# A change to a kernel

A Trainium2 kernel in Tile for eight cores. Each change is traced through the code before it is run; then its result is given, and at the end why.

## The inputs

From the reference program:

~~~python
D_MODEL = 1024
BATCH = 1
SEQ = 512
DEPTH = 1
GRID_W = 64
CTX_LEN = 256
HEAD_DIM = 64
N_HEADS = 16
N_KV_HEADS = 4
GROUP = N_HEADS // N_KV_HEADS
ATTN_W = N_HEADS * HEAD_DIM
KV_W = N_KV_HEADS * HEAD_DIM
WINDOW = 128
ATTN_BLOCK = 128
ATTN_SCALE = HEAD_DIM ** -0.5
ROPE_BASE = 10000.0
ROPE_PAIRS = HEAD_DIM // 4
POOL_WINDOWS = (2, 4, 8, 16)
N_POOL_GROUPS = len(POOL_WINDOWS)
POOL_W = D_MODEL
POOL_GROUP_W = POOL_W // N_POOL_GROUPS
IN_W = ATTN_W + 2 * KV_W + POOL_W + 2 * D_MODEL
SPLIT_POINTS = (ATTN_W, ATTN_W + KV_W, ATTN_W + 2 * KV_W,
                ATTN_W + 2 * KV_W + POOL_W, ATTN_W + 2 * KV_W + POOL_W + D_MODEL)
N_EXPERTS = 32
TOP_K = 4
D_FF = D_MODEL
SWIGLU_ALPHA = 1.702
SWIGLU_LIMIT = 7.0
EXPERT_BLOCK = 128
NORM_EPS = 1e-5
NEG_INF = -1e30
kernel_name = 'hybrid_dit_gqa_pool_moe_block'
_drawn_inputs = setup_float32
def setup_float32(seed: int = 0) -> dict:
    key = jax.random.key(0)
    ks = jax.random.split(key, 24)
    def nrm(k, shape, scale):
        return jax.random.normal(k, shape, jnp.float32) * scale
    D = D_MODEL
    return {
        'x': nrm(ks[0], (BATCH, SEQ, D), 1.0),
        'c': nrm(ks[1], (BATCH, D), 1.0),
        'ctx': nrm(ks[2], (BATCH, CTX_LEN, D), 1.0),
        'c_ctx': nrm(ks[3], (D,), 1.0),
        'w_ada': nrm(ks[4], (DEPTH, D, 6 * D), 0.5 * D ** -0.5),
        'b_ada': nrm(ks[5], (DEPTH, 6 * D), 0.02),
        'norm1_g': 1.0 + nrm(ks[6], (DEPTH, D), 0.02),
        'norm2_g': 1.0 + nrm(ks[7], (DEPTH, D), 0.02),
        'w_in': nrm(ks[8], (DEPTH, D, IN_W), D ** -0.5),
        'b_in': nrm(ks[9], (DEPTH, IN_W), 0.02),
        'attn_sink': nrm(ks[10], (DEPTH, N_HEADS), 0.5),
        'w_pool': nrm(ks[11], (DEPTH, N_POOL_GROUPS, POOL_GROUP_W, POOL_GROUP_W), POOL_GROUP_W ** -0.5),
        'pool_scale': 1.0 + nrm(ks[12], (DEPTH, POOL_W), 0.02),
        'w_attn_br': nrm(ks[13], (DEPTH, ATTN_W, D), ATTN_W ** -0.5),
        'w_pool_br': nrm(ks[14], (DEPTH, POOL_W, D), POOL_W ** -0.5),
        'w_out': nrm(ks[15], (DEPTH, D, D), D ** -0.5),
        'w_router': nrm(ks[16], (DEPTH, D, N_EXPERTS), D ** -0.5),
        'b_router': nrm(ks[17], (DEPTH, N_EXPERTS), 0.01),
        'w_gu': nrm(ks[18], (DEPTH, N_EXPERTS, D, 2 * D_FF), D ** -0.5),
        'b_gu': nrm(ks[19], (DEPTH, N_EXPERTS, 2 * D_FF), 0.02),
        'w_down': nrm(ks[20], (DEPTH, N_EXPERTS, D_FF, D), D_FF ** -0.5),
        'b_down': nrm(ks[21], (DEPTH, N_EXPERTS, D), 0.02),
        'final_g': 1.0 + nrm(ks[22], (D,), 0.02),
    }
def setup_float32(seed=0):
    import zlib
    import numpy as np
    out = dict(_drawn_inputs(seed))
    spreads = {}
    factors = {'ctx': 3.335,
     'norm1_g': 8.0,
     'norm2_g': 19.682,
     'b_in': 6.552,
     'attn_sink': 8.0,
     'pool_scale': 7.963,
     'b_router': 48.84,
     'b_gu': 42.091,
     'b_down': 64.0,
     'final_g': 8.326}
    for name, (base, spread) in spreads.items():
        noise = np.random.default_rng([zlib.crc32(name.encode()), seed]).standard_normal(out[name].shape)
        drawn = base * np.exp(spread * noise) if base else spread * noise
        out[name] = __import__('jax').numpy.asarray(drawn.astype(out[name].dtype))
    for name, factor in factors.items():
        out[name] = (out[name] * factor).astype(out[name].dtype)
    return out
def setup_inputs():
    return {k: jnp.asarray(v).astype(jnp.bfloat16) for k, v in setup_float32(0).items()}
~~~

## The kernel

This version passes the check below. Parts that the changes do not touch are left out, as marked.

~~~python
import numpy as np
import ml_dtypes
import concourse.bass as bass
import concourse.tile as tile
from concourse import mybir
bf = mybir.dt.bfloat16
f32 = mybir.dt.float32
AF = mybir.ActivationFunctionType
ALU = mybir.AluOpType
AX = mybir.AxisListType
CORES8 = ("core_a", "core_b", "hbm")
D = 1024
SEQ = 512
C = 96
NE = 4
SCALE = 64.0 ** -0.5
EPS = 1e-5
WINDOW_NS = 2000
def input_shard_spec():
    return {
        "w_attn_br": (None, None, CORES8),
        "w_pool_br": (None, None, CORES8),
# ... lines 23 to 31 left out
def _consts():
# ... lines 33 to 55 left out
    iota = np.tile(np.arange(C, dtype=np.float32)[None, :], (n, 1))
# ... lines 57 to 59 left out
    for g, w in enumerate((2, 4, 8, 16)):
        h = w // 2
        B = np.zeros((SEQ, SEQ), np.float64)
# ... lines 63 to 66 left out
        BT = B.T
# ... lines 68 to 72 left out
def kernel(tc, ins, outs):
    nc = tc.nc
    V, S, G, T = nc.vector, nc.scalar, nc.gpsimd, nc.tensor
# ... lines 76 to 80 left out
    GROUPS = [list(range(8))]
    SYNC = mybir.DependencyInfo(mybir.DependencyClass.Sync, mybir.DependencyReason.DATA)
    with (
        tc.tile_pool(name="per", bufs=1) as per,
        tc.tile_pool(name="ring", bufs=6) as ring,
        tc.tile_pool(name="ps", bufs=4, space=bass.MemoryType.PSUM) as ps,
        tc.tile_pool(name="ps2", bufs=2, space=bass.MemoryType.PSUM) as ps2,
    ):
        def bank(shape, dt=f32):
            return ps.tile(shape, dt, tag="b", name="b")
        def rsqrt(o, v, tmp):
            yi = o.bitcast(mybir.dt.int32)
            V.tensor_scalar(yi, v.bitcast(mybir.dt.int32), 1, None, ALU.arith_shift_right)
            V.tensor_scalar(yi, yi, -1.0, 1597463007.0, ALU.mult, ALU.add)
            for _ in range(2):
                V.scalar_tensor_tensor(tmp, o, -0.5, o, ALU.mult, ALU.mult)
                V.tensor_tensor(tmp, tmp, v, ALU.mult)
                V.scalar_tensor_tensor(o, tmp, 1.5, o, ALU.add, ALU.mult)
        def bank2(shape, dt=f32):
            return ps2.tile(shape, dt, tag="b2", name="b2")
        CA = per.tile([128, 128 * 5 + C], bf, name="CA")
        ident, ones, ML, MR, US = (CA[:, i * 128:(i + 1) * 128] for i in range(5))
        IOTA = CA[:, 640:640 + C]
        am_all = per.tile([128, 16, 512], bf, name="am_all")
        attn_all, merged_all = am_all[:, 0:8, :], am_all[:, 8:16, :]
        pool_all = per.tile([128, 8, 512], bf, name="pool_all")
        out_all = am_all[0:64].rearrange("p (r h) f -> p r (h f)", h=2)
        modA = per.tile([128, 8, 2, 2], f32, name="modA")
        modB = per.tile([128, 8, 4], f32, name="modB")
        st_all = per.tile([128, 8, 132], f32, name="st_all")
        x1_all = per.tile([128, 8, 64], f32, name="x1_all")
        cols = per.tile([128, 73], f32, name="cols")
        bgu = per.tile([128, 64], f32, name="bgu")
        bdn = per.tile([4, 1024], bf, name="bdn")
        x1T = per.tile([128, 512], f32, name="x1T")
        PW = per.tile([C, NE, 512], bf, name="PW")
        xg = per.tile([128, NE, 8, C], bf, name="xg")
        modx = per.tile([128, 4, 8], f32, name="modx")
        wq = []
        def chained_load(out, in_, ns):
            d = nc.sync.dma_start(out=out, in_=in_)
            after = 0
            for prev, pns in reversed(wq):
                if after >= WINDOW_NS:
                    tc.add_manual_dep(d.ins, prev.ins.name, SYNC, reason="stream window")
                    break
                after += pns
            wq.append((d, ns))
            return d
        nch = [0]
        late_pool = [None]
        def chunk(shape):
            i = nch[0]
            nch[0] += 1
            pool = ring if i < 6 or 14 <= i < 20 else late_pool[0]
            return pool.tile(shape, bf, tag="w", name="w")
        def load_gu(e, qs):
            wg = ins["w_gu"][0, e].rearrange("(k p) f -> p k f", p=128)
            gu = []
            for q in qs:
                w = chunk([128, 2, 2048])
                for h in range(2):
                    for z in range(2):
                        chained_load(w[:, h, z * 1024:(z + 1) * 1024], wg[:, 2 * q + h, z * 1024:(z + 1) * 1024], 795)
                gu.append(w)
            return gu
        def load_dn(e):
            wd = ins["w_down"][0, e].rearrange("(k p) f -> p k f", p=128)
            dn = []
            for q in range(2):
                w = chunk([128, 4, 1024])
                for h in range(4):
                    chained_load(w[:, h, :], wd[:, 4 * q + h, :], 795)
                dn.append(w)
            return dn
        def load_expert(e):
            gu = load_gu(e, range(4))
            return gu, load_dn(e)
# ... lines 159 to 163 left out
        with cc_cm as cc:
            sm = cc.sems
            with tc.tile_pool(name="brp", bufs=1) as br:
                ar_cm = tc.tile_pool(name="early", bufs=1, side="right")
                er = ar_cm.__enter__()
                cx = er.tile([128, 2, 8], bf, name="cx")
                nc.sync.dma_start(out=cx[:, 0, :], in_=ins["c"][0].rearrange("(p k) -> p k", k=8))
                nc.scalar.dma_start(out=cx[:, 1, :], in_=ins["c_ctx"][:].rearrange("(p k) -> p k", k=8))
                wadA = er.tile([128, 8, 256], bf, name="wadA", tag="wadA")
                wada = ins["w_ada"][0].rearrange("(p k) c -> p k c", k=8)
                chained_load(wadA[:], wada[:, :, bass.ds(pid * 256, 256)], 1556)
                rowA = er.tile([56, 128], bf, name="rowA")
# ... lines 176 to 178 left out
                CF = er.tile([128, 1152], f32, name="CF")
                ROT, COS, SIN = CF[:, 0:128], CF[:, 128:640], CF[:, 640:1152]
                xin = er.tile([128, 6, 1024], bf, name="xin", tag="x12")
                rows = er.tile([17, 128], bf, name="rows")
                brow = er.tile([33, 576], bf, name="brow")
                G.memset(brow[:], 0.0)
                brr = er.tile([1, 34], bf, name="brr")
                shr = er.tile([128, 8, 33], bf, name="shr")
                G.memset(shr[:], 0.0)
                V1 = er.tile([128, 6, 65], bf, name="V1")
                V.memset(V1[:, :, 64:65], 1.0)
                KT = er.tile([65, 768], bf, name="KT")
                V.memset(KT[64:65, :], 1.0)
                stdr = er.tile([33, 768], bf, name="stdr")
                V.memset(stdr[:], 0.0)
                onef = br.tile([128, 1], bf, name="onef")
                V.memset(onef[:], 1.0)
# ... lines 196 to 198 left out
                win = er.tile([128, 8, 832], bf, name="win")
                wi = ins["w_in"][0].rearrange("(k p) c -> p k c", p=128)
                ldx = lambda t: chained_load(xin[:, t, :], ins["x"][0, t * 128:(t + 1) * 128, :] if t < 4 else ins["ctx"][0, (t - 4) * 128:(t - 3) * 128, :], 795)
                tiny = lambda o, i_: nc.sync.dma_start(out=o, in_=i_)
                for t in range(4):
                    ldx(t)
                tiny(brow[0:1, 192:256], bin_[0:1, bass.ds(kcol, 64)])
                chained_load(win[:, :, 192:256], wi[:, :, bass.ds(kcol, 64)], 728)
                tiny(brow[0:1, 0:128], bin_[0:1, bass.ds(pid * 128, 128)])
                chained_load(win[:, :, 0:128], wi[:, :, bass.ds(pid * 128, 128)], 1456)
                tiny(brow[0:1, 256:320], bin_[0:1, bass.ds(vcol, 64)])
                chained_load(CF[:, 640:1152], cf_d[:, 640:1152], 800)
                tiny(brow[32:33, 192:256], bin_[0:1, bass.ds(kcol, 64)])
                chained_load(CF[:, 0:640], cf_d[:, 0:640], 1000)
                tiny(brow[32:33, 256:320], bin_[0:1, bass.ds(vcol, 64)])
                ldx(4)
                tiny(brr[:, 0:2], ins["attn_sink"][0:1, :])
                ldx(5)
                tiny(brow[0:1, 320:448], bin_[0:1, bass.ds(pid * 128 + 3584, 128)])
                chained_load(win[:, :, 256:320], wi[:, :, bass.ds(vcol, 64)], 728)
                tiny(brow[0:1, 448:576], bin_[0:1, bass.ds(pid * 128 + 2560, 128)])
                chained_load(win[:, :, 320:576], wi[:, :, bass.ds((pid // 2) * 256 + 1536, 256)], 1589)
                tiny(brr[:, 2:34], ins["b_router"][0:1, :])
                chained_load(win[:, :, 576:704], wi[:, :, bass.ds(pid * 128 + 3584, 128)], 1456)
                tiny(rows[0:8, :], ins["norm2_g"][0].rearrange("(a b) -> a b", b=128))
                chained_load(win[:, :, 704:832], wi[:, :, bass.ds(pid * 128 + 2560, 128)], 1456)
                tiny(rows[8:16, :], ins["final_g"][:].rearrange("(a b) -> a b", b=128))
                tiny(rows[16:17, :], ins["pool_scale"][0:1, :])
                poolB = er.tile([128, 5, 128], bf, name="poolB")
                chained_load(poolB[:].rearrange("p a b -> p (a b)"), cp_d[bass.ds(pid // 2, 1), :, :].rearrange("g p f -> (g p) f"), 496)
                wpool = er.tile([128, 2, 128], bf, name="wpool")
                chained_load(wpool[:], ins["w_pool"][0, 0].rearrange("(a p) d -> p a d", p=128), 364)
                wadB = ring.tile([128, 8, 512], bf, tag="w", name="wadB")
                chained_load(wadB[:], wada[:, :, bass.ds(pid * 512 + 2048, 512)], 3144)
                wab = br.tile([128, 8, 128], bf, name="wab")
                wpb = br.tile([128, 8, 128], bf, name="wpb")
                wout = br.tile([128, 8, 128], bf, name="wout")
                wr = br.tile([128, 8, 32], bf, name="wr")
# ... lines 237 to 239 left out
                gurow = er.tile([64, 128], bf, name="gurow")
                tiny(gurow[:], ins["b_gu"][0].rearrange("e (j p) -> (e j) p", p=128))
                tiny(bdn[:], ins["b_down"][0])
                Wt = [load_expert(0)]
                ET = mybir.EngineType
                ms_cm = tc.manual_schedule(engines={ET.PE, ET.Activation, ET.DVE})
                ms_cm.__enter__()
                wz = er.tile([128, 512], bf, name="wz", tag="raw")
                V.memset(wz[:], 0.0)
                def warm(n):
                    p = bank([128, 512])
                    for _ in range(n):
                        T.matmul(p[:], wz[:, 0:128], wz[:], start=True, stop=True)
                warm(8)
                th = er.tile([128, 16], f32, name="th")
                cflat = cx[:].rearrange("p v k -> p (v k)")
                S.activation(th[:], cflat, AF.Tanh, scale=0.5)
                V.tensor_scalar(th[:], th[:], 0.5, 0.5, ALU.mult, ALU.add)
                scf = er.tile([128, 2, 8], f32, name="scf")
                V.tensor_tensor(scf[:].rearrange("p v k -> p (v k)"), th[:], cflat, ALU.mult)
                sc = er.tile([128, 2, 2, 8], bf, name="sc")
# ... lines 261 to 269 left out
                mA0 = er.tile([128, 2, 2], f32, name="mA0")
                V.tensor_copy(mA0[:], pa[:, :, 0:2])
                mA = er.tile([128, 2, 2], f32, name="mA")
                V.tensor_tensor(mA[:], mA0[:], pa[:, :, 2:4], ALU.add)
                inc = cc.remote_dma_broadcast_einops(modA[:], mA[:], remote_sem=sm[0], repeat="R p a b -> S p R a b")
                ssq = er.tile([128, 6], f32, name="ssq")
                rs1 = er.tile([128, 6], f32, name="rs1")
                rtmp = er.tile([128, 6], f32, name="rtmp")
                std = er.tile([128, 6], bf, name="std")
                rsh = er.tile([128, 2, 6], bf, name="rsh")
                xT = er.tile([128, 8, 768], bf, name="xT")
                jk = er.tile([128, 1024], bf, name="jk", tag="t1")
                rsB = er.tile([128, 768], f32, name="rsB")
                cosr = er.tile([128, 512], f32, name="cosr")
                sinr = er.tile([128, 512], f32, name="sinr")
                gs1 = er.tile([128, 2, 8], f32, name="gs1")
                wc = er.tile([128, 8, 128], bf, name="wc")
                ws = er.tile([128, 8, 320], bf, name="ws", tag="wadA")
                bro = er.tile([33, 576], bf, name="bro")
                def xtrans(t):
                    p = bank([128, 8, 128], bf)
                    for k in range(8):
                        T.transpose(p[:, k, :], xin[:, t, k * 128:(k + 1) * 128], ident)
                    return p
                def xsq(t):
                    S.activation(jk[:], xin[:, t, :], AF.Square, accum_out=ssq[:, t:t + 1])
                def stats_ops(a, b):
                    o, v, tmp = rs1[:, a:b], ssq[:, a:b], rtmp[:, a:b]
                    oi, vi = o.bitcast(mybir.dt.int32), v.bitcast(mybir.dt.int32)
                    ops = [lambda: V.tensor_scalar(v, v, 1.0 / D, EPS, ALU.mult, ALU.add),
                           lambda: V.tensor_scalar(oi, vi, 1, None, ALU.arith_shift_right),
                           lambda: V.tensor_scalar(oi, oi, -1.0, 1597463007.0, ALU.mult, ALU.add)]
                    for _ in range(2):
                        ops += [lambda: V.scalar_tensor_tensor(tmp, o, -0.5, o, ALU.mult, ALU.mult),
                                lambda: V.tensor_tensor(tmp, tmp, v, ALU.mult),
                                lambda: V.scalar_tensor_tensor(o, tmp, 1.5, o, ALU.add, ALU.mult)]
                    ops += [lambda: V.tensor_copy(rsh[:, 0, a:b], o),
                            lambda: V.tensor_tensor(std[:, a:b], v, o, ALU.mult),
                            lambda: V.tensor_tensor(rsh[:, 1, a:b], o, rsh[:, 0, a:b], ALU.subtract)]
                    return ops
                def weave(*lists):
                    lists = [list(l) for l in lists]
                    while any(lists):
                        for l in lists:
                            if l:
                                l.pop(0)()
                def stats_mm(a, b):
                    n = (b - a) * 128
                    prs = bank2([128, 512])
                    pst_ = bank2([33, 512])
                    for t in range(a, b):
                        o = slice((t - a) * 128, (t - a + 1) * 128)
                        T.matmul(pst_[:, o], std[:, t:t + 1].to_broadcast([128, 33]), ident, start=True, stop=True)
                        for j in range(2):
                            T.matmul(prs[:, o], rsh[:, j, t:t + 1].to_broadcast([128, 128]), ident, start=(j == 0), stop=(j == 1))
                    row = 0 if a == 0 else 32
                    S.copy(stdr[row:row + 1, a * 128:b * 128], pst_[row:row + 1, 0:n])
                    S.copy(rsB[:, a * 128:b * 128], prs[:, 0:n])
                    return prs
                mAr = modA[:].rearrange("p r j v -> p v (r j)")
                w5 = win[:].rearrange("p k (c j f) -> p k c j f", j=2, f=16)
                b5 = brow[0:1, :].rearrange("p (c j f) -> p c j f", j=2, f=16)
                for t in range(4):
                    p = xtrans(t)
                    xsq(t)
                    V.tensor_copy(xT[:, :, t * 128:(t + 1) * 128], p[:])
                warm(5)
                cc.wait_inc(sm[0], inc, acquire=[modA[:]])
                V.scalar_tensor_tensor(gs1[:], mAr[:, :, 8:16], 1.0, cols[:, 16:24].unsqueeze(1).to_broadcast([128, 2, 8]), ALU.add, ALU.add)
                for v in range(2):
                    V.tensor_tensor(shr[:, :, 32 * v], mAr[:, v, 0:8], cols[:, 8:16], ALU.add)
                V.tensor_tensor(gs1[:], gs1[:], cols[:, 0:8].unsqueeze(1).to_broadcast([128, 2, 8]), ALU.mult)
                for c_ in range(2):
                    V.tensor_scalar(w5[:, :, 4 + c_, 0, :], w5[:, :, 6 + c_, 1, :], -1.0, None, ALU.mult)
                    V.tensor_copy(w5[:, :, 4 + c_, 1, :], w5[:, :, 6 + c_, 0, :])
                V.tensor_scalar(b5[:, 4:6, 0, :], b5[:, 6:8, 1, :], -1.0, None, ALU.mult)
                V.tensor_copy(b5[:, 4:6, 1, :], b5[:, 6:8, 0, :])
                def scale(lo, hi):
                    return [lambda k=k: V.tensor_scalar(ws[:, k, lo:hi], win[:, k, lo:hi], gs1[:, 0, k:k + 1], None, ALU.mult) for k in range(8)]
                def proj(w, c0, n, lo, hi):
                    p = bank([n, hi - lo])
                    for k in range(8):
                        T.matmul(p[:], w[:, k, c0:c0 + n], xT[:, k, lo:hi], start=(k == 0), stop=False)
                    return p
                def proj_bias(p, b0, n, lo, hi):
                    T.matmul(p[:], bro[:, b0:b0 + n], stdr[:, lo:hi], start=False, stop=True)
                n4 = lambda ap: ap.rearrange("p (n q) -> p n q", n=4)
                Q2 = er.tile([65, 4, 2, 128], bf, name="Q2")
                weave(stats_ops(0, 4), scale(128, 256))
                pk = proj(ws, 128, 128, 0, 512)
                for op in scale(0, 128):
                    op()
                pbr = bank([33, 256])
                for k in range(8):
                    T.matmul(pbr[:], shr[:, k, :], win[:, k, 0:256], start=(k == 0), stop=(k == 7))
                xsq(4)
                prs = stats_mm(0, 4)
                pq = proj(ws, 0, 128, 0, 512)
                V.tensor_tensor(bro[:, 0:256], pbr[:], brow[:, 0:256], ALU.add)
                V.tensor_tensor(sinr[:], SIN, prs[:], ALU.mult)
                G.tensor_tensor(cosr[:], COS, rsB[:, 0:512], ALU.mult)
                proj_bias(pk, 128, 128, 0, 512)
                proj_bias(pq, 0, 128, 0, 512)
                p4 = xtrans(4)
                p5 = xtrans(5)
                raw = er.tile([128, 512], f32, tag="raw", name="raw")
                xsq(5)
                S.copy(raw[:], pq[:])
                t1 = er.tile([128, 512], f32, tag="t1", name="t1")
                t2 = er.tile([128, 512], f32, tag="t2", name="t2")
                V.tensor_tensor(t1[0:64], pk[0:64], sinr[0:64], ALU.mult)
                V.tensor_tensor(t2[0:64], pk[64:128], cosr[64:128], ALU.mult)
                V.tensor_tensor(KT[0:64, 0:512], t1[0:64], t2[0:64], ALU.add)
                rq = bank2([128, 512])
                T.matmul(rq[:], ROT, raw[:], start=True, stop=True)
                t2 = er.tile([128, 512], f32, tag="t2", name="t2")
                V.tensor_tensor(t2[:], pq[:], cosr[:], ALU.mult)
                V.tensor_copy(xT[:, :, 512:640], p4[:])
                V.tensor_copy(xT[:, :, 640:768], p5[:])
                t1 = er.tile([128, 512], f32, tag="t1", name="t1")
                qops = [lambda: V.tensor_tensor(t1[:], rq[:], sinr[:], ALU.mult)]
                for a in range(2):
                    sl = slice(a * 64, a * 64 + 64)
                    qops.append(lambda a=a, sl=sl: V.tensor_tensor(Q2[0:64, :, a, :], n4(t1[sl, :]), n4(t2[sl, :]), ALU.add))
                wcops = [lambda k=k: V.tensor_scalar(wc[:, k, :], win[:, k, 192:320], gs1[:, 1, k:k + 1], None, ALU.mult) for k in range(8)]
                weave(stats_ops(4, 6), wcops + qops)
                pkc = proj(wc, 0, 64, 512, 768)
                for op in scale(256, 320):
                    op()
                pbv = bank([33, 64])
                for k in range(8):
                    T.matmul(pbv[:], shr[:, k, :], win[:, k, 256:320], start=(k == 0), stop=(k == 7))
                V.tensor_tensor(bro[:, 256:320], pbv[:], brow[:, 256:320], ALU.add)
                stats_mm(4, 6)
                proj_bias(pkc, 192, 64, 512, 768)
                V.tensor_tensor(KT[0:64, 512:768], pkc[:], rsB[0:64, 512:768], ALU.mult)
                pb = bank([128, 34])
                T.matmul(pb[:], ones[0:1, :], brr[:], start=True, stop=True)
                nsink = er.tile([128, 2], f32, name="nsink")
                psink = er.tile([128, 2], f32, name="psink")
                brb = br.tile([128, 32], f32, name="brb")
                V.tensor_copy(brb[:], pb[:, 2:34])
                V.tensor_scalar(psink[:], pb[:, 0:2], 1.0 / SCALE, None, ALU.mult)
                V.tensor_scalar(nsink[:], pb[:, 0:2], -1.0 / SCALE, None, ALU.mult)
                un = er.tile([128, 4, 256], bf, name="un")
                def vproj():
                    pvv = bank([128, 6, 64])
                    for t in range(6):
                        w_, c0 = (ws, 256) if t < 4 else (wc, 64)
                        for k in range(8):
                            T.matmul(pvv[:, t, :], xT[:, k, t * 128:(t + 1) * 128], w_[:, k, c0:c0 + 64], start=(k == 0), stop=False)
                        T.matmul(pvv[:, t, :], stdr[:, t * 128:(t + 1) * 128], bro[:, 256:320], start=False, stop=True)
                    return pvv
                def uscale(lo, hi):
                    for k in range(lo, hi):
                        S.activation(win[:, k, 320:576], win[:, k, 320:576], AF.Copy, scale=gs1[:, 0, k:k + 1])
                def uproj(t):
                    p = bank([128, 256])
                    for k in range(8):
                        T.matmul(p[:], xT[:, k, t * 128:(t + 1) * 128], win[:, k, 320:576], start=(k == 0), stop=(k == 7))
                    S.activation(un[:, t, :], p[:], AF.Copy, scale=rs1[:, t:t + 1])
                attn = er.tile([128, 512], bf, name="attn")
                att = {}
                def band(n):
                    return max(n - 1, 0), min(n + 1, 3) + 1
                def pass1(n):
                    lo, hi = band(n)
                    nl = hi - lo
                    H = nl * 64 + 128
                    mx = er.tile([128, 2], f32, tag="mx", name="mx", bufs=2)
                    for a in range(2):
                        s = bank2([128, 2, 512])
                        q = Q2[0:64, n, a, :]
                        if nl == 2:
                            pieces = [(s[:, 0, 0:256], KT[0:64, lo * 128:hi * 128]), (s[:, 1, 0:256], KT[0:64, 512:768])]
                            masks = [(s[:, 0, 128:256], MR)] if n == 0 else [(s[:, 0, 0:128], ML)]
                        else:
                            pieces = [(s[:, 0, 0:320], KT[0:64, lo * 128:lo * 128 + 320]),
                                      (s[:, 1, 64:320], KT[0:64, 512:768]),
                                      (s[:, 1, 0:64], KT[0:64, lo * 128 + 320:hi * 128])]
                            masks = [(s[:, 0, 0:128], ML), (s[:, 0, 256:320], MR[:, 0:64]), (s[:, 1, 0:64], MR[:, 64:128])]
                        for o, kk in pieces:
                            T.matmul(o, q, kk, start=True, stop=False, skip_group_check=True)
                        for o, mm in masks:
                            T.matmul(o, ident, mm, start=False, stop=True, skip_group_check=True)
                        V.tensor_reduce(mx[:, a:a + 1], s[:, :, 0:H], AX.XY, ALU.max)
                    nm = er.tile([128, 2], bf, tag="nm", name="nm", bufs=2)
                    V.scalar_tensor_tensor(nm[:], mx[:], -1.0, nsink[:], ALU.mult, ALU.min)
                    att[n] = nm
                def pass1b(n):
                    nm = att[n]
                    pn = bank([65, 2, 128])
                    for a in range(2):
                        T.matmul(pn[:, a, :], nm[:, a:a + 1].to_broadcast([128, 65]), ident, start=True, stop=True)
                    V.tensor_copy(Q2[64:65, n, :, :], pn[64:65])
                    es = er.tile([128, 2], f32, tag="es", name="es", bufs=2)
                    V.tensor_tensor(es[:], nm[:], psink[:], ALU.add)
                    S.activation(es[:], es[:], AF.Exp, scale=SCALE)
                    att[n] = es
                def pass2(n):
                    lo, hi = band(n)
                    kts = [4, 5] + list(range(lo, hi))
                    PT = er.tile([128, 5, 2, 128], bf, tag="PT", name="PT", bufs=2)
                    q = Q2[:, n, :, :]
                    for g in range(0, len(kts), 2):
                        sub = kts[g:g + 2]
                        p = bank([128, 2, 2, 128])
                        for j, kt in enumerate(sub):
                            masked = kt < 4 and kt != n
                            T.matmul(p[:, j], KT[:, kt * 128:(kt + 1) * 128], q, start=True, stop=not masked, skip_group_check=True)
                            if masked:
                                m_ = MR if kt < n else ML
                                for a in range(2):
                                    T.matmul(p[:, j, a, :], ident, m_, start=False, stop=(a == 1), skip_group_check=True)
                        S.activation(PT[:, g:g + len(sub)], p[:, 0:len(sub)], AF.Exp, scale=SCALE)
                    att[n] = (att[n], PT, kts)
                def pv(n):
                    es, PT, kts = att[n]
                    po = bank([128, 2, 65])
                    for a in range(2):
                        for i, kt in enumerate(kts):
                            T.matmul(po[:, a, :], PT[:, i, a, :], V1[:, kt, :], start=(i == 0), stop=(i == len(kts) - 1))
                    V.tensor_tensor(es[:], es[:], po[:, :, 64], ALU.add)
                    V.reciprocal(es[:], es[:])
                    an = er.tile([128, 2, 64], bf, tag="an", name="an", bufs=2)
                    V.tensor_tensor(an[:], po[:, :, 0:64], es[:].unsqueeze(2).to_broadcast([128, 2, 64]), ALU.mult)
                    att[n] = an
                def fin(n):
                    p = bank([128, 128], bf)
                    T.transpose(p[:], att[n][:].rearrange("p a d -> p (a d)"), ident)
                    V.tensor_copy(attn[:, n * 128:(n + 1) * 128], p[:])
                def send_attn(h):
                    return cc.remote_dma_broadcast_einops(attn_all[:, :, h * 256:(h + 1) * 256], attn[:, h * 256:(h + 1) * 256], remote_sem=sm[2 if h == 0 else 9], repeat="R p f -> S p R f")
                pass1(0)
                pvv = vproj()
                uscale(0, 8)
                pass1b(0)
                pass1(1)
                V.tensor_tensor(V1[:, :, 0:64], pvv[:], rs1[:].unsqueeze(2).to_broadcast([128, 6, 64]), ALU.mult)
                pass2(0)
                pass1b(1)
                pass1(2)
                pv(0)
                pass2(1)
                uproj(0)
                pass1b(2)
                pass1(3)
                fin(0)
                pv(1)
                pass2(2)
                uproj(1)
                pass1b(3)
                fin(1)
                i2 = send_attn(0)
                pv(2)
                pass2(3)
                uproj(2)
                fin(2)
                pv(3)
                uproj(3)
                fin(3)
                i3 = send_attn(1)
                pr2 = bank([128, 17], bf)
                T.transpose(pr2[:], rows[:], ident[0:17, 0:17])
                V.tensor_copy(cols[:, 56:73], pr2[:])
                diff = er.tile([128, 2, 512], bf, name="diff")
                for ct in range(2):
                    p = bank([128, 512])
                    for t in range(4):
                        o = p[:, t * 128:(t + 1) * 128]
                        lst = [(t, 1 if t == 0 else 2 if t == 3 else 0)]
                        if t > 0:
                            lst.append((t - 1, 3))
                        if t < 3:
                            lst.append((t + 1, 4))
                        for i, (src, bi) in enumerate(lst):
                            T.matmul(o, un[:, src, ct * 128:(ct + 1) * 128], poolB[:, bi, :], start=(i == 0), stop=(i == len(lst) - 1), skip_group_check=True)
                    S.copy(diff[:, ct, :], p[:])
                pm = bank([128, 512])
                for ct in range(2):
                    T.matmul(pm[:], wpool[:, ct, :], diff[:, ct, :], start=(ct == 0), stop=(ct == 1))
                pl = er.tile([128, 512], bf, name="pl")
                V.tensor_scalar(pl[:], pm[:], cols[:, 72:73], None, ALU.mult)
                i1 = cc.remote_dma_broadcast_einops(pool_all[:], pl[:], remote_sem=sm[1], repeat="R p f -> S p R f")
                ms_cm.__exit__(None, None, None)
                pbg = bank([33, 256])
                for k in range(8):
                    T.matmul(pbg[:], shr[:, k, :], win[:, k, 576:832], start=(k == 0), stop=(k == 7))
                V.tensor_tensor(bro[:, 320:576], pbg[:], brow[:, 320:576], ALU.add)
                for k in range(8):
                    G.tensor_scalar(win[:, k, 576:832], win[:, k, 576:832], gs1[:, 0, k:k + 1], None, ALU.mult)
                sg = []
                for g, c0 in ((0, 704), (1, 576)):
                    p = proj(win, c0, 128, 0, 512)
                    proj_bias(p, c0 - 256, 128, 0, 512)
                    t_ = br.tile([128, 512], f32, name=f"sg{g}")
                    V.tensor_tensor(t_[:], p[:], rsB[:, 0:512], ALU.mult)
                    S.activation(t_[:], t_[:], AF.Tanh, scale=0.5)
                    V.tensor_scalar(t_[:], t_[:], 0.5, 0.5, ALU.mult, ALU.add)
                    sg.append(t_)
# ... lines 570 to 573 left out
                mB = br.tile([128, 4], f32, name="mB")
                mB0 = br.tile([128, 4], f32, name="mB0")
# ... lines 576 to 578 left out
                xsT = br.tile([128, 512], bf, name="xsT")
                V.tensor_copy(xsT[:], xT[:, bass.ds(pid, 1), 0:512].rearrange("p a b -> p (a b)"))
                pg = bank([128, 64], bf)
                T.transpose(pg[:], gurow[:], ident[0:64, 0:64])
                V.tensor_copy(bgu[:], pg[:])
                ar_cm.__exit__(None, None, None)
                late_cm = tc.tile_pool(name="late", bufs=8, side="right", reuse_waits="tile")
# ... lines 586 to 593 left out
                mg = br.tile([128, 512], bf, name="mg")
                im = []
                for h in range(2):
                    hs = slice(h * 256, (h + 1) * 256)
                    cc.wait_inc(sm[2 if h == 0 else 9], (i2, i3)[h], acquire=[attn_all[:, :, hs]])
                    pa_ = bank([128, 256])
                    for k in range(8):
# ... lines 601 to 606 left out
                my = br.tile([128, 8], f32, name="my")
# ... lines 608 to 610 left out
                shb = br.tile([128, 8, 128], bf, name="shb")
# ... lines 612 to 615 left out
                c0 = br.tile([128, 32], f32, name="c0")
                V.tensor_tensor(c0[:], pc0[:], brb[:], ALU.add)
                sq = br.tile([128, 512], bf, name="sq")
                yh = br.tile([128, 2, 512], bf, name="yh")
                pst = bank([128, 4, 33])
                py = bank([128, 4, 128], bf)
                yn = br.tile([128, 512], bf, name="yn")
                wrl = wr[:, bass.ds(pid, 1), :].rearrange("p a b -> p (a b)")
                wrs = br.tile([128, 32], bf, name="wrs")
                V.tensor_copy(wrs[:], wrl)
                st = br.tile([128, 132], f32, name="st")
                iyn = 0
                for h in range(2):
                    hs = slice(h * 256, (h + 1) * 256)
                    cc.wait_inc(sm[3 if h == 0 else 10], im[h], acquire=[merged_all[:, :, hs]])
                    po_ = bank([128, 256])
                    for k in range(8):
# ... lines 633 to 651 left out
                tot = br.tile([128, 4, 33], f32, name="tot")
                rs2 = br.tile([128, 4], f32, name="rs2")
                vr2 = br.tile([128, 2, 4], f32, name="vr2")
# ... lines 655 to 659 left out
                L = br.tile([128, 4, 32], f32, name="L")
                for t in range(4):
                    V.scalar_tensor_tensor(L[:, t, :], tot[:, t, 0:32], rs2[:, t:t + 1], c0[:], ALU.mult, ALU.add)
                m8 = br.tile([128, 4, 8], f32, name="m8")
                for t in range(4):
                    V.max(m8[:, t, :], L[:, t, :])
                e4 = br.tile([128, 4, 4], f32, name="e4")
                V.tensor_tensor(e4[:], m8[:, :, 0:4], m8[:, :, 0:1].to_broadcast([128, 4, 4]), ALU.subtract)
                S.activation(e4[:], e4[:], AF.Exp)
                den = br.tile([128, 4], f32, name="den")
                V.tensor_reduce(den[:], e4[:], AX.X, ALU.add)
                V.reciprocal(den[:], den[:])
                Lm = br.tile([128, 4, 4], f32, name="Lm")
                V.tensor_copy(Lm[:], L[:, :, bass.ds(pid * 4, 4)])
                mk = br.tile([128, 4, 4], f32, name="mk")
                V.tensor_tensor(mk[:], Lm[:], m8[:, :, 3:4].to_broadcast([128, 4, 4]), ALU.is_ge)
                mkb = br.tile([128, 2, 4, 4], bf, name="mkb")
# ... lines 677 to 683 left out
                pos = br.tile([128, 4, 4], f32, name="pos")
                V.tensor_copy(pos[:], ppos[:])
                ge = br.tile([128, 4, 4], f32, name="ge")
# ... lines 687 to 690 left out
                rk = br.tile([128, 4, 4], f32, name="rk")
                V.tensor_tensor(rk[:], mk[:], rs2[:].unsqueeze(2).to_broadcast([128, 4, 4]), ALU.mult)
                oh = br.tile([128, NE, 4, C], bf, name="oh")
                ow = br.tile([128, NE, 4, C], bf, name="ow")
# ... lines 695 to 713 left out
            with tc.tile_pool(name="work", bufs=2, reuse_waits="tile") as work:
                y = work.tile([C, NE, 1024], bf, name="y", tag="y", bufs=1)
                for e in range(2, NE):
                    Wt.append(load_expert(e))
                sel = work.tile([NE, NE, C], bf, tag="sel", name="sel", bufs=1)
                V.tensor_scalar(sel[:], ident[0:NE, 0:NE].unsqueeze(2).to_broadcast([NE, NE, C]), 2.0, None, ALU.mult)
                yc = work.tile([128, 8, 512], bf, tag="yc", name="yc", bufs=1)
                for e in range(NE):
                    gu, dn = Wt[e]
                    act = work.tile([128, 8, C], bf, tag="act", name="act")
                    xe = xg[:, e]
                    for hf in range(2):
# ... lines 726 to 735 left out
                        g_ = work.tile([128, 4, C], bf, tag="g_", name="g_")
                        l_ = work.tile([128, 4, C], bf, tag="l_", name="l_")
                        t_ = work.tile([128, 4, C], bf, tag="t_", name="t_")
# ... lines 739 to 771 left out
                x2 = work.tile([128, 8, 64], f32, tag="x2", name="x2", bufs=1)
                V.tensor_tensor(x2[:], pf[:].rearrange("p (k t) -> p k t", k=8), x1_all[:], ALU.add)
                sq2 = work.tile([128, 8, 64], bf, tag="sq2", name="sq2", bufs=1)
# ... lines 775 to 778 left out
                r3 = work.tile([128, 64], f32, tag="r3", name="r3", bufs=1)
                vr3 = work.tile([128, 2, 64], f32, tag="vr3", name="vr3", bufs=1)
                V.tensor_scalar(vr3[:, 0], pss[:], 1.0 / D, EPS, ALU.mult, ALU.add)
                rsqrt(r3[:], vr3[:, 0], vr3[:, 1])
                xf = work.tile([128, 8, 64], f32, tag="xf", name="xf", bufs=1)
                V.tensor_tensor(xf[:], x2[:], cols[:, 64:72].unsqueeze(2).to_broadcast([128, 8, 64]), ALU.mult)
                xo = work.tile([128, 8, 64], bf, tag="xo", name="xo", bufs=1)
# ... lines 786 to 789 left out
                zo = work.tile([64, 1024], bf, tag="zo", name="zo", bufs=1)
# ... lines 791 to 797 left out
~~~

## The check

Each version is built for the chip and then run in the instruction-level simulator with its race detector on. The run must end, and the outputs must be finite and agree with the reference within bounds. A version can fail by a data race, a semaphore race, a deadlock, NaN or inf, wrong values, a read of memory that it has not written, or a refusal by the build. The simulator fills memory that was never written with NaN and refuses most reads of bytes that still belong to an earlier tile. Tile gives a tile its slot at its first write; tiles of one tag take their slots in the order in which the code first writes them, while other ready work may be reordered; a deadlock over slots is found when the kernel is built. The race detector takes semaphore waits and drains, with what follows from them, as order. Queue order serves between TensorE's matmuls and transposes, except in the row-tile case below; on another engine it does not order a compute instruction's write after an earlier compute instruction's read, whatever the distance. It also counts as data races, when nothing orders them, two engines on one PSUM bank and 32-partition quadrant, reads included; two matmuls from different row tiles of one tiling mode into one bank and quadrant; and two Pool instructions in which different Q7 cores both read or both write the same 16 partitions, the cores being counted from each operand's start partition. A wait on an engine's compute instruction covers its earlier compute instructions. Most reads of SBUF or PSUM bytes last written under another tensor's name are refused, padding included.

## Change 1, to the kernel above

~~~diff
--- before.py
+++ after.py
@@ -356,50 +356,50 @@
                 n4 = lambda ap: ap.rearrange("p (n q) -> p n q", n=4)
                 Q2 = er.tile([65, 4, 2, 128], bf, name="Q2")
                 weave(stats_ops(0, 4), scale(128, 256))
+                pbr = bank([33, 256])
+                for k in range(8):
+                    T.matmul(pbr[:], shr[:, k, :], win[:, k, 0:256], start=(k == 0), stop=(k == 7))
                 pk = proj(ws, 128, 128, 0, 512)
                 for op in scale(0, 128):
                     op()
-                pbr = bank([33, 256])
-                for k in range(8):
-                    T.matmul(pbr[:], shr[:, k, :], win[:, k, 0:256], start=(k == 0), stop=(k == 7))
+                V.tensor_tensor(bro[:, 0:256], pbr[:], brow[:, 0:256], ALU.add)
                 xsq(4)
                 prs = stats_mm(0, 4)
+                xsq(5)
+                p4 = xtrans(4)
+                proj_bias(pk, 128, 128, 0, 512)
+                p5 = xtrans(5)
                 pq = proj(ws, 0, 128, 0, 512)
-                V.tensor_tensor(bro[:, 0:256], pbr[:], brow[:, 0:256], ALU.add)
-                V.tensor_tensor(sinr[:], SIN, prs[:], ALU.mult)
-                G.tensor_tensor(cosr[:], COS, rsB[:, 0:512], ALU.mult)
-                proj_bias(pk, 128, 128, 0, 512)
                 proj_bias(pq, 0, 128, 0, 512)
-                p4 = xtrans(4)
-                p5 = xtrans(5)
+                pbv = bank2([33, 64])
+                for k in range(8):
+                    T.matmul(pbv[:], shr[:, k, :], win[:, k, 256:320], start=(k == 0), stop=(k == 7))
+                for k in range(8):
+                    G.tensor_scalar(wc[:, k, :], win[:, k, 192:320], gs1[:, 1, k:k + 1], None, ALU.mult)
+                S.copy(xT[:, :, 512:640], p4[:])
+                S.copy(xT[:, :, 640:768], p5[:])
                 raw = er.tile([128, 512], f32, tag="raw", name="raw")
-                xsq(5)
                 S.copy(raw[:], pq[:])
                 t1 = er.tile([128, 512], f32, tag="t1", name="t1")
                 t2 = er.tile([128, 512], f32, tag="t2", name="t2")
-                V.tensor_tensor(t1[0:64], pk[0:64], sinr[0:64], ALU.mult)
-                V.tensor_tensor(t2[0:64], pk[64:128], cosr[64:128], ALU.mult)
-                V.tensor_tensor(KT[0:64, 0:512], t1[0:64], t2[0:64], ALU.add)
+                kops = [lambda: V.tensor_tensor(sinr[:], SIN, prs[:], ALU.mult),
+                        lambda: V.tensor_tensor(cosr[:], COS, prs[:], ALU.mult),
+                        lambda: V.tensor_tensor(t1[0:64], pk[0:64], sinr[0:64], ALU.mult),
+                        lambda: V.tensor_tensor(t2[0:64], pk[64:128], cosr[64:128], ALU.mult),
+                        lambda: V.tensor_tensor(KT[0:64, 0:512], t1[0:64], t2[0:64], ALU.add),
+                        lambda: V.tensor_tensor(bro[:, 256:320], pbv[:], brow[:, 256:320], ALU.add)]
+                weave(stats_ops(4, 6)[:6], kops)
                 rq = bank2([128, 512])
                 T.matmul(rq[:], ROT, raw[:], start=True, stop=True)
+                t1 = er.tile([128, 512], f32, tag="t1", name="t1")
                 t2 = er.tile([128, 512], f32, tag="t2", name="t2")
-                V.tensor_tensor(t2[:], pq[:], cosr[:], ALU.mult)
-                V.tensor_copy(xT[:, :, 512:640], p4[:])
-                V.tensor_copy(xT[:, :, 640:768], p5[:])
-                t1 = er.tile([128, 512], f32, tag="t1", name="t1")
-                qops = [lambda: V.tensor_tensor(t1[:], rq[:], sinr[:], ALU.mult)]
+                qops = [lambda: V.tensor_tensor(t2[:], pq[:], cosr[:], ALU.mult),
+                        lambda: V.tensor_tensor(t1[:], rq[:], sinr[:], ALU.mult)]
                 for a in range(2):
                     sl = slice(a * 64, a * 64 + 64)
                     qops.append(lambda a=a, sl=sl: V.tensor_tensor(Q2[0:64, :, a, :], n4(t1[sl, :]), n4(t2[sl, :]), ALU.add))
-                wcops = [lambda k=k: V.tensor_scalar(wc[:, k, :], win[:, k, 192:320], gs1[:, 1, k:k + 1], None, ALU.mult) for k in range(8)]
-                weave(stats_ops(4, 6), wcops + qops)
+                weave(stats_ops(4, 6)[6:], qops)
                 pkc = proj(wc, 0, 64, 512, 768)
-                for op in scale(256, 320):
-                    op()
-                pbv = bank([33, 64])
-                for k in range(8):
-                    T.matmul(pbv[:], shr[:, k, :], win[:, k, 256:320], start=(k == 0), stop=(k == 7))
-                V.tensor_tensor(bro[:, 256:320], pbv[:], brow[:, 256:320], ALU.add)
                 stats_mm(4, 6)
                 proj_bias(pkc, 192, 64, 512, 768)
                 V.tensor_tensor(KT[0:64, 512:768], pkc[:], rsB[0:64, 512:768], ALU.mult)
@@ -412,22 +412,23 @@
                 V.tensor_scalar(psink[:], pb[:, 0:2], 1.0 / SCALE, None, ALU.mult)
                 V.tensor_scalar(nsink[:], pb[:, 0:2], -1.0 / SCALE, None, ALU.mult)
                 un = er.tile([128, 4, 256], bf, name="un")
-                def vproj():
-                    pvv = bank([128, 6, 64])
-                    for t in range(6):
-                        w_, c0 = (ws, 256) if t < 4 else (wc, 64)
+                for k in range(8):
+                    S.activation(win[:, k, 256:576], win[:, k, 256:576], AF.Copy, scale=gs1[:, 0, k:k + 1])
+                def vcproj():
+                    p = bank([128, 2, 64])
+                    for t in (4, 5):
                         for k in range(8):
-                            T.matmul(pvv[:, t, :], xT[:, k, t * 128:(t + 1) * 128], w_[:, k, c0:c0 + 64], start=(k == 0), stop=False)
-                        T.matmul(pvv[:, t, :], stdr[:, t * 128:(t + 1) * 128], bro[:, 256:320], start=False, stop=True)
-                    return pvv
-                def uscale(lo, hi):
-                    for k in range(lo, hi):
-                        S.activation(win[:, k, 320:576], win[:, k, 320:576], AF.Copy, scale=gs1[:, 0, k:k + 1])
-                def uproj(t):
-                    p = bank([128, 256])
-                    for k in range(8):
-                        T.matmul(p[:], xT[:, k, t * 128:(t + 1) * 128], win[:, k, 320:576], start=(k == 0), stop=(k == 7))
-                    S.activation(un[:, t, :], p[:], AF.Copy, scale=rs1[:, t:t + 1])
+                            T.matmul(p[:, t - 4, :], xT[:, k, t * 128:(t + 1) * 128], wc[:, k, 64:128], start=(k == 0), stop=False)
+                        T.matmul(p[:, t - 4, :], stdr[:, t * 128:(t + 1) * 128], bro[:, 256:320], start=False, stop=True)
+                    V.tensor_tensor(V1[:, 4:6, 0:64], p[:], rs1[:, 4:6].unsqueeze(2).to_broadcast([128, 2, 64]), ALU.mult)
+                def vuproj(t):
+                    p = bank([128, 320])
+                    T.matmul(p[:], xT[:, 0, t * 128:(t + 1) * 128], win[:, 0, 256:576], start=True, stop=False)
+                    T.matmul(p[:, 0:64], stdr[:, t * 128:(t + 1) * 128], bro[:, 256:320], start=False, stop=False)
+                    for k in range(1, 8):
+                        T.matmul(p[:], xT[:, k, t * 128:(t + 1) * 128], win[:, k, 256:576], start=False, stop=(k == 7))
+                    V.tensor_scalar(V1[:, t, 0:64], p[:, 0:64], rs1[:, t:t + 1], None, ALU.mult)
+                    S.activation(un[:, t, :], p[:, 64:320], AF.Copy, scale=rs1[:, t:t + 1])
                 attn = er.tile([128, 512], bf, name="attn")
                 att = {}
                 def band(n):
@@ -501,32 +502,31 @@
                 def send_attn(h):
                     return cc.remote_dma_broadcast_einops(attn_all[:, :, h * 256:(h + 1) * 256], attn[:, h * 256:(h + 1) * 256], remote_sem=sm[2 if h == 0 else 9], repeat="R p f -> S p R f")
                 pass1(0)
-                pvv = vproj()
-                uscale(0, 8)
+                vcproj()
                 pass1b(0)
+                vuproj(0)
                 pass1(1)
-                V.tensor_tensor(V1[:, :, 0:64], pvv[:], rs1[:].unsqueeze(2).to_broadcast([128, 6, 64]), ALU.mult)
                 pass2(0)
+                vuproj(1)
                 pass1b(1)
+                pv(0)
                 pass1(2)
-                pv(0)
                 pass2(1)
-                uproj(0)
+                fin(0)
+                vuproj(2)
                 pass1b(2)
+                pv(1)
                 pass1(3)
-                fin(0)
-                pv(1)
                 pass2(2)
-                uproj(1)
-                pass1b(3)
                 fin(1)
                 i2 = send_attn(0)
+                vuproj(3)
+                pass1b(3)
                 pv(2)
                 pass2(3)
-                uproj(2)
                 fin(2)
                 pv(3)
-                uproj(3)
+                warm(1)
                 fin(3)
                 i3 = send_attn(1)
                 pr2 = bank([128, 17], bf)
~~~

### Trace

Step 1. The diff, hunk by hunk.
- 1a. `pbr` (tag "b") and its 8 matmuls move before `pk`. The add into `bro[:, 0:256]` moves before `stats_mm(0, 4)`.
- 1b. `xsq(5)`, `xtrans(4)`, `xtrans(5)` and `proj_bias(pk...)` move before `pq`.
- 1c. `pbv` moves earlier, from tag "b" to "b2".
- 1d. `wc` scaling moves from VectorE to Pool. The copies of `p4` and `p5` into `xT` move to ScalarE.
- 1e. `cosr` is now VectorE from `prs`. `stats_ops(4, 6)` is split at 6 and woven with `kops`, then `qops`.
- 1f. `vproj`, `uscale`, `uproj` and `scale(256, 320)` go. An in-place scale of `win[:, k, 256:576]`, `vcproj` and `vuproj` come in.
- 1g. The attention order changes, and `warm(1)` is added between `pv(3)` and `fin(3)`. It touches one "b" bank and reads `wz` (pool `er`, tag "raw").

Step 2. Slots of tag "b" (4) through 1a and 1b. `pbr` is the first, `pk` the second, `p4` the third, `p5` the fourth, `pq` the fifth. Does `pq` find a slot? `pbr` has one reader, `V.tensor_tensor(bro[:, 0:256], pbr[:], ...)`, which stands earlier in the VectorE order and needs only earlier TensorE work. Live after it: `pk`, `p4`, `p5`, `pq`, exactly 4. The next "b" tile is `pkc`, and by then `p4` and `p5` have been read by the ScalarE copies, `pk` by `kops` and `pq` by `S.copy(raw[:], pq[:])` and `qops`. The tag gets through, provided that ScalarE itself moves on past `raw`.

Step 3. Tag "b2" (2 slots). `stats_mm(0, 4)` takes both, `prs` and `pst_`. `pbv` is the third. `pst_` is freed by `S.copy(stdr[...])`, which comes before anything that waits on `pbv`. If it took the slot of `prs` instead, it would wait for the sinr and cosr ops, items 0 and 1 of `kops`, which stand before item 5, the reader of `pbv`. `rq` follows once `prs` or `pbv` is done. `stats_mm(4, 6)` needs both slots after `qops` has read `rq`. No cycle arises in this tag.

Step 4. Weave counts. `stats_ops` returns 3 + 2·3 + 3 = 12 ops. `[:6]` is the mean, two shift ops and the first Newton round; `[6:]` is the second round and the three outputs. The second call rebuilds the same views, so `rs1` and `rtmp` carry on. Both lists in the first weave have 6 items. Do the lambdas see the wrong `t1`? They run inside `weave`, before `t1` is rebound, so they use the first one. `jk` shares tag "t1", and its last writer, `xsq(5)`, now comes before the first write of `t1`.

Step 5. Operands. `G.tensor_scalar(wc...)` has only SBUF operands: `win`, `gs1`, `wc`. The ScalarE copies read bf16 PSUM, which is legal for reads, and write SBUF. `wc` and `pbv` read unscaled `win[:, :, 256:320]` before the in-place ScalarE scaling in code order, so the tracked write-after-read holds them apart. `vuproj` writes 320 fp32 = 1280 bytes, within one 2048-byte bank.

Step 6. Accumulation in `vuproj`. The k = 0 matmul with `start=True` clears the bank's bits and sets columns 0 to 319. The bias matmul on 0:64 adds where the bits are set, and k = 1 to 7 add after it. In the Trainium skill's PSUM page, a matmul without first_mm adds where the bit is set, so columns 0:64 hold product plus bias. The values are right.

Step 7. V1 readiness. `pv(0)` reads kt 4, 5, 0, 1: `vcproj`, `vuproj(0)` and `vuproj(1)` precede it. `pv(1)` needs 0..2, and `vuproj(2)` precedes it. `pv(2)` needs 1..3, and `vuproj(3)` precedes it. `pv(3)` needs 2, 3, which are present. `un` tiles 0 to 3 are all written before the pooling matmuls.

Step 8. `warm(1)`. Its body is `T.matmul(p[:], wz[:, 0:128], wz[:], start=True, stop=True)`. Who owns the bytes of `wz` at that point? The declarations are `wz = er.tile([128, 512], bf, name="wz", tag="raw")` and `raw = er.tile([128, 512], f32, tag="raw", name="raw")`, in `er`, opened by `tc.tile_pool(name="early", bufs=1, side="right")`. Neither overrides `bufs`, so the two tiles share one slot. Before the change the printed uses of `wz` were `warm(8)` and `warm(5)`, both ahead of `raw`.

Step 9. Following the slot.
- `V.memset(wz[:], 0.0)` gives the slot to `wz`.
- `raw` is first written by `S.copy(raw[:], pq[:])` on ScalarE, and that write needs the slot released.
- The release of `wz` depends on all of its accessors. The last one is now the matmul in `warm(1)`, after `pv(3)`.
- TensorE order, from the code: `T.matmul(rq[:], ROT, raw[:], ...)`, `pkc`, `pass1(0)`, ..., `pv(3)`, then `warm(1)`. The rq matmul reads `raw`, so it waits for `S.copy(raw...)`.

So the ScalarE copy waits for the warm matmul, and the warm matmul stands behind the rq matmul, which waits for the copy.

Step 10. Could reordering break the cycle by hoisting `warm(1)` ahead of `raw`? The region lies inside `tc.manual_schedule(engines={ET.PE, ET.Activation, ET.DVE})`, entered before `wz` and exited only after `i1`, so TensorE and ScalarE keep code order. Even with free order, the "b" tile `p` in `warm(1)` comes after those of `pass2(3)` and `pv(3)`, and tiles of one tag are first written in code order. Those banks depend on `Q2`, which comes from `rq`, which comes from `raw`. The cycle closes on either reading.

Step 11. Could it instead run and read stale bytes? That would need `raw` to get the slot while `wz` still has an accessor to come, which the release rule excludes. A memset of a fresh `wz` would also avoid it, but no such line is in the diff; `warm` closes over the one `wz`. Omitted lines (261 to 269 among them) cannot add a slot to this tag in a way that the printed calls show.

Step 12. Weighing. The bank rotation, the V1 order, the weave split and the accumulation all hold up. The `wz`/`raw` cycle is certain on every schedule and is met when slots are assigned, before any simulated value. The forecast is that the build finds a deadlock over the "raw" slot.

Verdict before the run: it deadlocks (chance of passing: 3 in 100).

### Result

The version deadlocked.

~~~text
concourse.bass_interp.DeadlockException: Deadlock detected!
Tile raw_470 (needed by I-471, InstTensorCopy from kernel.py::382) is waiting for a slot of tag 'raw' (without tag= or offset=, a tile's tag is its name) of pool 'early' (bufs=1); all of that tag's slots are held by wz_237.
Tile w_230 (needed by I-231, InstDMACopy from kernel.py::121) is waiting for a slot of tag 'w' (without tag= or offset=, a tile's tag is its name) of pool 'ring' (bufs=6); all of that tag's slots are held by w_205, w_210, w_215, w_220, w_225, wadB_192.
If the tiles on a line above must be live at the same time, raise bufs= for their tag or give some of them another tag.
Core 0, ins I-487, InstMatmult from kernel.py::393 deadlocked waiting for instruction I-471, InstTensorCopy from kernel.py::382 to complete in instruction I-487
Core 0, ins I-491, InstTensorTensor from kernel.py::396 deadlocked waiting for instruction I-471, InstTensorCopy from kernel.py::382 to complete in instruction I-491
Core 0, ins I-492, InstTensorTensor from kernel.py::304 deadlocked waiting for instruction I-491, InstTensorTensor from kernel.py::396 to start in instruction I-492
Core 0, ins I-493, InstTensorTensor from kernel.py::397 deadlocked waiting for instruction I-487, InstMatmult from kernel.py::393 to complete in instruction I-493
Core 0, ins I-493, InstTensorTensor from kernel.py::397 deadlocked waiting for instruction I-492, InstTensorTensor from kernel.py::304 to start in instruction I-493
Core 0, ins I-494, InstTensorScalarPtr from kernel.py::305 deadlocked waiting for instruction I-492, InstTensorTensor from kernel.py::304 to complete in instruction I-494
Core 0, ins I-494, InstTensorScalarPtr from kernel.py::305 deadlocked waiting for instruction I-493, InstTensorTensor from kernel.py::397 to start in instruction I-494
Core 0, ins I-495, InstTensorTensor from kernel.py::400 deadlocked waiting for instruction I-491, InstTensorTensor from kernel.py::396 to complete in instruction I-495
[cut]
~~~

## Trying a fix

Step 9 found this fault: raw_470, first written by I-471 at line 382, waits for wz_237, and I-487 at line 393 holds `warm(1)` behind it. `wz` needs a slot whose next tile comes after `warm(1)`; tag "pl" does, at equal size.

~~~diff
--- before.py
+++ after.py
@@ -245,5 +245,5 @@
                 ms_cm = tc.manual_schedule(engines={ET.PE, ET.Activation, ET.DVE})
                 ms_cm.__enter__()
-                wz = er.tile([128, 512], bf, name="wz", tag="raw")
+                wz = er.tile([128, 512], bf, name="wz", tag="pl")
                 V.memset(wz[:], 0.0)
                 def warm(n):
~~~

`raw` gets its slot alone. `pl` is first written after `warm(1)` in code, and that matmul depends on nothing that comes from `pl`, so no cycle arises. Both tiles hold 1024 bytes per partition, so the pool does not grow. The remaining risk is a fault that the deadlock hid, most likely the bias matmul on `p[:, 0:64]` inside the 320-column group of `vuproj`. A pass is likely. Chance of passing: 84 in 100.

The patched version passed the check.

The pass confirms that `wz` in tag "pl" frees the "raw" slot and that `vuproj`, the risk named in the forecast, passes the check. The patch cures the fault, though it was not run on a chip. It keeps all of the change, `warm(1)` included, and the only order it adds is that the first write of `pl` waits for the last use of `wz`, which already stands earlier in the code. No other printed place needs mending.

## Why change 1 failed

A tile is released only when its last accessor has run. With one slot to a tag, a later tile of that tag must therefore not be needed by work that must come before that accessor, whether through data, through slots or through the fixed order of an engine. The rule rests on Tile's slot release and on `manual_schedule`. Before the change, the printed calls `warm(8)` and `warm(5)` both stood ahead of `raw`, which protected these lines.

On a chip. The build stops while the instructions are being ordered, so no program exists and nothing reaches a chip.

The trace in hindsight. The forecast of the trace was right. Steps 8 and 9 decided it, and they hold.

Step 4 has a false phrase: "its last writer, `xsq(5)`, now comes before the first write of `t1`". The "now" is wrong, since `xsq(5)` already stood before `t1` in the earlier kernel; the diff only moves it further forward. The same step also counts "two shift ops"; only the second op shifts (`ALU.arith_shift_right`), and the third multiplies by -1.0 and adds the constant 1597463007.0. The count of 12 and the split at 6 stand.

The deadlock agrees with step 10. The pass of the patched version supports steps 2, 3, 6 and 7. The verdict rested on printed lines, though step 11 admits that lines 261 to 269 were unseen.

To carry over. When a change adds a late use of a helper that closes over a tile, find that tile's tag and `bufs`, and check that no later tile of the same tag that needs this tile's slot must be written before the new use can run, whether through data, through slots or through the fixed order of an engine.
